# A change to a kernel

A Trainium2 kernel in raw Bass. Each change is traced through the code before it is run; then its result is given, and at the end why.

## The inputs

From the reference program:

~~~python
D_MODEL = 1024
BATCH = 1
SEQ = 256
DEPTH = 2
DEC_BATCH = 8
DEC_SEQ = 4
PAST_LEN = 2048
PAGE_SIZE = 128
SSD_HEAD_DIM = 64
SSD_INNER = D_MODEL
SSD_HEADS = SSD_INNER // SSD_HEAD_DIM
SSD_GROUPS = 2
SSD_HPG = SSD_HEADS // SSD_GROUPS
SSD_STATE = 128
SSD_CONV = 4
SSD_CHUNK = 128
SSD_CONV_DIM = SSD_INNER + 2 * SSD_GROUPS * SSD_STATE
SSD_IN = SSD_INNER + SSD_CONV_DIM + SSD_HEADS
RWKV_HEAD_DIM = 64
RWKV_DIM = D_MODEL
RWKV_HEADS = RWKV_DIM // RWKV_HEAD_DIM
RWKV_DECAY_LORA = 64
RWKV_A_LORA = 64
RWKV_GATE_LORA = 128
RWKV_IN = 3 * RWKV_DIM + RWKV_DECAY_LORA + RWKV_A_LORA + RWKV_GATE_LORA
RWKV_LN_EPS = 64e-5
MLA_HEADS = 8
MLA_NOPE = 128
MLA_ROPE = 64
MLA_QK = MLA_NOPE + MLA_ROPE
MLA_V = 128
MLA_Q_RANK = 512
MLA_KV_RANK = 256
MLA_IN = MLA_Q_RANK + MLA_KV_RANK + MLA_ROPE
MLA_OUT = MLA_HEADS * MLA_V
ROPE_BASE = 10000.0
Q_BLOCK = 128
IN_DIM = SSD_IN + RWKV_IN + MLA_IN
N_BRANCH = 3
D_FF = 2816
FFN_CONV = 3
NORM_EPS = 1e-6
~~~

The reference program's inputs, by name, type and shape:

~~~text
x_prompt: float32 [1, 256, 1024]
x_sample: float32 [8, 4, 1024]
cache_kv_latent: float32 [2, 160, 128, 256]
cache_k_rope: float32 [2, 160, 128, 64]
page_table: int32 [8, 16]
state_ssm: float32 [2, 8, 16, 64, 128]
state_ssm_conv: float32 [2, 8, 3, 1536]
state_rwkv: float32 [2, 8, 16, 64, 64]
state_rwkv_shift: float32 [2, 8, 3328]
state_ffn_conv: float32 [2, 8, 2, 5632]
norm_mix_g: float32 [2, 1024]
w_in: float32 [2, 1024, 6736]
ssd_conv_w: float32 [2, 4, 1536]
ssd_conv_b: float32 [2, 1536]
ssd_dt_bias: float32 [2, 16]
ssd_a_log: float32 [2, 16]
ssd_d: float32 [2, 16]
ssd_norm_g: float32 [2, 1024]
rwkv_shift_mu: float32 [2, 3328]
rwkv_w0: float32 [2, 1024]
rwkv_w_up: float32 [2, 64, 1024]
rwkv_a0: float32 [2, 1024]
rwkv_a_up: float32 [2, 64, 1024]
rwkv_g_up: float32 [2, 128, 1024]
rwkv_k_k: float32 [2, 1024]
rwkv_k_a: float32 [2, 1024]
rwkv_r_k: float32 [2, 16, 64]
rwkv_ln_g: float32 [2, 1024]
rwkv_ln_b: float32 [2, 1024]
mla_q_a_g: float32 [2, 512]
mla_w_q_b: float32 [2, 512, 8, 192]
mla_kv_a_g: float32 [2, 256]
mla_w_kb: float32 [2, 256, 8, 128]
mla_w_vb: float32 [2, 256, 8, 128]
mla_q_norm_g: float32 [2, 192]
mla_k_norm_g: float32 [2, 192]
w_gate: float32 [2, 1024, 3072]
b_gate: float32 [2, 3072]
w_o_ssd: float32 [2, 1024, 1024]
w_o_rwkv: float32 [2, 1024, 1024]
w_o_mla: float32 [2, 1024, 1024]
w_out: float32 [2, 1024, 1024]
norm_ffn_g: float32 [2, 1024]
ffn_w_up: float32 [2, 1024, 5632]
ffn_conv_w: float32 [2, 3, 5632]
ffn_conv_b: float32 [2, 5632]
ffn_w_down: float32 [2, 2816, 1024]
~~~

## The kernel

This version passes the check below. Parts that the changes do not touch are left out, as marked.

~~~python
from contextlib import ExitStack
import numpy as np
import concourse.bass as bass
from concourse import mybir
F32 = mybir.dt.float32
I32 = mybir.dt.int32
F32R = mybir.dt.float32r
ALU = mybir.AluOpType
ACT = mybir.ActivationFunctionType
AX = mybir.AxisListType
ds = bass.ds
P = 128
D = 1024
DT = D // P
SEQ = 256
DEPTH = 2
NB = 8
NS = 4
NSAM = NB * NS
T = SEQ + NSAM
# ... lines 21 to 23 left out
SSD_HEADS, SSD_GROUPS, SSD_STATE = 16, 2, 128
SSD_CONV_DIM = D + 2 * SSD_GROUPS * SSD_STATE
CT = SSD_CONV_DIM // P
SSD_IN = D + SSD_CONV_DIM + SSD_HEADS
RWKV_IN = 3 * D + 256
RT = RWKV_IN // P
HEADS, NOPE, ROPE, QRANK, KVRANK = 8, 128, 64, 512, 256
QK = NOPE + ROPE
D_FF = 2816
FT = D_FF // P
# ... lines 34 to 36 left out
OFF_RWKV = SSD_IN
OFF_MLA = SSD_IN + RWKV_IN
CH = 64
RING = 3
BANK = 512
PARAM_ROWS = [
    [("norm_mix_g", 8), ("rwkv_shift_mu", 26), ("rwkv_w0", 8), ("rwkv_a0", 8), ("rwkv_k_k", 8),
     ("rwkv_k_a", 8), ("rwkv_r_k", 8), ("rwkv_ln_g", 8), ("rwkv_ln_b", 8), ("b_gate", 24),
     ("norm_ffn_g", 8)],
    [("ssd_conv_w", 48), ("ssd_conv_b", 12), ("ssd_norm_g", 8), ("mla_q_a_g", 4),
     ("mla_kv_a_g", 2), ("ffn_conv_b", 44)],
# ... lines 48 to 50 left out
PCOL = {}
# ... lines 52 to 54 left out
        PCOL[_name] = (_t * P + _at, _n)
# ... lines 56 to 60 left out
CCOL = {}
# ... lines 62 to 69 left out
        at, n = CCOL[name]
# ... lines 71 to 91 left out
    inv = np.float32(10000.0) ** (-np.arange(32, dtype=np.float32) / np.float32(32))
    cos, sin = np.zeros((P, 96), np.float32), np.zeros((P, 96), np.float32)
    for n, (first, rows) in enumerate(TOK):
# ... lines 95 to 120 left out
    def __init__(self, eng, sem, base=0):
        self.eng, self.sem, self.base, self.n = eng, sem, base, 0
# ... lines 123 to 129 left out
    def col(self, name, j=0, n=None, rows=P):
        at, width = CCOL[name]
        return self.const[0:rows, at + j:at + (width if n is None else j + n)]
    def par(self, name, j=0, n=1):
        at, width = PCOL[name]
        return self.params[:, at + j:at + j + n]
# ... lines 136 to 139 left out
        sp = " ".join(names)
        first = f"(l {names[0]})" if names else "l"
        return s.rearrange(f"l {sp} -> {first} {' '.join(names[1:])}")
class Stage:
# ... lines 144 to 152 left out
    def sem(self, name):
        s = self.nc.alloc_semaphore(name + self.tag)
        self.sems.append(s)
        return s
    def sb(self, name, shape, dt=F32):
        return self.ctx.enter_context(self.nc.sbuf_tensor(name + self.tag, shape, dt))
    def ps(self, name, shape, dt=F32):
        return self.ctx.enter_context(self.nc.psum_tensor(name + self.tag, shape, dt))
    def block(self):
        return self.nc.Block(no_gpsimd_drain=True)
# ... lines 163 to 178 left out
def load_x(nc, k):
    with Stage(nc) as st:
        x_tm = st.sb("x_tm", [P, 3, D])
        banks = st.ps("x_banks", [P, 8, BANK])
        loaded, transposed, copied = st.sem("x_loaded"), st.sem("x_transposed"), st.sem("x_copied")
        with st.block() as block:
            @block.sync
            def _(sp):
                sp.dma_start(k.const[:, :], k.d["const"]).then_inc(loaded, 16)
                sp.dma_start(x_tm[:, 0:2, :], k.d["x_prompt"].rearrange("o (n p) d -> p (o n) d", p=P)).then_inc(loaded, 16)
                sp.dma_start(x_tm[0:NSAM, 2, :], k.d["x_sample"].rearrange("b t d -> (b t) d")).then_inc(loaded, 16)
            @block.tensor
            def _(pe):
                pe.wait_ge(loaded, 48)
                for d in range(DT):
                    for n, (first, rows) in enumerate(TOK):
                        last = nc.tensor.transpose(banks[:, d, first:first + rows],
                                                   x_tm[0:rows, n, d * P:(d + 1) * P], k.col("ident", 0, rows, rows))
                    last.then_inc(transposed, 1)
            @block.vector
            def _(dve):
# ... lines 200 to 305 stand in the diff
    at = (turn * RING + slot) * width + first_col
    sp.dma_start(ring[:, slot, :].rearrange("p (t n) -> p t n", n=width),
                 w[:, ds(at, width)].rearrange("(t p) n -> p t n", p=P)).then_inc(loaded[slot], 16)
def round_unit(nc, act, ring, heads, loaded, multiplied, rounded, turn, slot, first, per=16, tiles=DT * 2):
    act.wait_ge(loaded[slot], (turn + 1) * per)
    if not first:
        act.wait_ge(multiplied, (turn - 1) * RING + (slot + 1))
    nc.scalar.copy(heads[:, slot, 0:tiles * P], ring[:, slot, 0:tiles * P]).then_inc(rounded, 1)
def rest_unit(ops, eng, ring, heads, rests, rounded, split, turn, slot, tiles=DT * 2):
    eng.wait_ge(rounded, turn * RING + (slot + 1))
    ops.tensor_tensor(rests[:, slot, 0:tiles * P], ring[:, slot, 0:tiles * P],
                            heads[:, slot, 0:tiles * P].bitcast(F32), ALU.subtract).then_inc(split, 1)
def product(nc, out, wh, wl, xh, xl, start, stop):
    nc.tensor.matmul(out, wh, xh, start=start, stop=False)
    nc.tensor.matmul(out, wh, xl, start=False, stop=False)
    return nc.tensor.matmul(out, wl, xh, start=False, stop=stop)
def ahead(turn, slot):
# ... lines 323 to 423 stand in the diff
        wa_up = st.sb("wa_up", [P, D])
        g_up = st.sb("g_up", [P, D])
# ... lines 426 to 432 left out
        banks = st.ps("prep_banks", [P, 8, BANK])
# ... lines 434 to 442 left out
        summed, before, to_end = st.sem("decay_sums_ready"), st.sem("sum_before_ready"), st.sem("sum_to_end_ready")
# ... lines 444 to 447 left out
            def _(sp):
                sp.dma_start(wa_up[0:64, :], k.ldram("rwkv_w_up")).then_inc(up_in, 16)
                sp.dma_start(wa_up[64:128, :], k.ldram("rwkv_a_up")).then_inc(up_in, 16)
                sp.dma_start(g_up[:, :], k.ldram("rwkv_g_up")).then_inc(up_in, 16)
# ... lines 452 to 509 left out
                nc.gpsimd.tensor_tensor(rk[:, :, :], rk[:, :, :], bc(k.par("rwkv_r_k", 0, DT), T), ALU.mult).then_inc(bonus_in, 1)
# ... lines 511 to 566 left out
        Ln = st.sb("L_level", [P, 4, 4, P])
# ... lines 568 to 580 left out
        banks = st.ps("tile_banks", [P, 8, BANK])
        S = k.Sbd
        made, kept = st.sem("pair_products_made"), st.sem("pair_products_kept")
# ... lines 584 to 629 left out
                        last = nc.tensor.transpose(banks[:, q, i * P:(i + 1) * P], Ln[:, q, i, :], k.col("ident"))
# ... lines 631 to 698 left out
                        last = nc.tensor.transpose(banks[:, 6 + t // 4, t % 4 * P:(t % 4 + 1) * P], S[:, t, :], k.col("ident"))
# ... lines 700 to 755 left out
                    nc.vector.tensor_tensor(X[:, q, :, :], Ln[:, q, :, :], m("ident"), ALU.add).then_inc(x_kept, 1)
                    dve.wait_ge(z_made, q + 1)
                    nc.vector.tensor_tensor(Y[:, q, :, :], bank(q), m("ident"), ALU.add).then_inc(y_kept, 1)
# ... lines 759 to 788 left out
                def _(sp):
                    sp.wait_ge(st_kept, 2)
                    sp.dma_start(k.ldram("p_rwkv").rearrange("o (t h) v k -> (o h v) t k", h=2), state_rows[:, :, :]).then_inc(st_out, 16)
                    sp.wait_ge(st_out, 16)
def rwkv_norm(nc, k):
    with Stage(nc) as st:
        y, sq = st.sb("y_centred", [P, 2, D]), st.sb("y_squares", [P, 2, D])
        mean, var = st.sb("head_mean", [P, 2, 16]), st.sb("head_var", [P, 2, 16])
        banks = st.ps("y_banks", [P, 4, BANK])
        centred, squared, summed, inverse, normed, turned, step = (st.sem(n) for n in (
            "y_centred", "y_squared", "squares_summed", "inverse_root", "y_normed", "y_turned", "dve_step"))
# ... lines 800 to 838 left out
                        last = nc.tensor.transpose(banks[:, 2 * n + t // 4, t % 4 * P:(t % 4 + 1) * P], y[:, n, t * P:(t + 1) * P], k.col("ident"))
# ... lines 840 to 843 left out
        ring = st.sb("mla_w", [P, 4, DT, 256])
        heads, rests = st.sb("mla_w_heads", [P, 2, DT, 256], F32R), st.sb("mla_w_rests", [P, 2, DT, 256], F32R)
        sq = st.sb("mla_sq", [P, 6, T])
        inv = st.sb("mla_inv", [P, 2, T])
# ... lines 848 to 850 left out
        banks = st.ps("mla_banks", [P, 8, BANK])
        loaded = [st.sem(f"weights_loaded{i}") for i in range(4)]
        rounded, split, kv_in = st.sem("weights_rounded"), st.sem("weights_split"), st.sem("w_kb_w_vb_loaded")
        made, kept, squared = st.sem("products_made"), st.sem("products_kept"), st.sem("squared")
        summed, inverse, scaled = st.sem("summed"), st.sem("inverse_root"), st.sem("scaled")
        turned, lat_kept, step = st.sem("transposed"), st.sem("latent_rows_ready"), st.sem("dve_step")
        rotated, back, back_kept, stored = st.sem("rotated"), st.sem("kpe_turned_back"), st.sem("kpe_T_ready"), st.sem("stored")
# ... lines 858 to 892 left out
                        last = nc.tensor.matmul(banks[:, n, 0:T], k.col("ones"), sq[:, t, :], start=t == t0, stop=t == t1 - 1)
# ... lines 894 to 896 left out
                    last = nc.tensor.transpose(banks[0:rows, 2, n * ROPE:(n + 1) * ROPE], kpeT[:, first:first + rows], k.col("ident", 0, ROPE, ROPE))
# ... lines 898 to 906 left out
                    last = nc.tensor.transpose(banks[0:ROPE, 5, first:first + rows], k.kpe_tm[0:rows, n, :], k.col("ident", 0, rows, rows))
# ... lines 908 to 968 left out
        sq = st.sb("qk_sq", [P, 2, HEADS, QK])
        rot = st.sb("q_rope_products", [P, 4, HEADS, 32])
        gain = st.sb("qk_gain", [P, QK])
        ss = st.sb("qk_sumsq", [P, 2, HEADS])
        banks = st.ps("qkv_banks", [P, 8, BANK])
        loaded, made, step = st.sem("weights_loaded"), st.sem("rows_made"), st.sem("dve_step")
        q_kept, k_kept, v_kept = st.sem("q_kept"), st.sem("k_kept"), st.sem("v_kept")
        q_rope, squared, summed, inverse, normed = (st.sem(n) for n in ("q_rotated", "squared", "summed", "inverse_root", "normed"))
        turned, t_kept = st.sem("bank_turned"), st.sem("bank_kept")
# ... lines 978 to 983 left out
            def _(sp):
                sp.dma_start(w_q[:, :, :], k.ldram("mla_w_q_b").rearrange("(t p) h e -> p t (h e)", p=P)).then_inc(loaded, 16)
# ... lines 986 to 1110 left out
        rows = st.sb("sample_rows", [NSAM, 6, D])
        banks = st.ps("attn_banks", [P, 8, BANK])
        row_turned, row_kept, rows_out = st.sem("rows_turned"), st.sem("rows_kept"), st.sem("rows_stored")
# ... lines 1114 to 1116 left out
        normed, turned, t_kept, out, o_kept, step = (st.sem(n) for n in ("probs_normed", "probs_turned", "probs_T_ready", "head_made", "head_kept", "dve_step"))
# ... lines 1118 to 1120 left out
            def _(sp):
                sp.wait_ge(row_kept, 12)
                sp.dma_start(k.d["scratch_vec"].rearrange("t n d -> t n d"), rows[:, :, :]).then_inc(rows_out, 16)
                sp.wait_ge(rows_out, 16)
# ... lines 1125 to 1141 left out
                            last = nc.tensor.transpose(banks[0:NSAM, 6 + g % 2, i * P:(i + 1) * P], k.samT[:, g // 2, 4 * (g % 2) + i, :], k.col("ident"))
# ... lines 1143 to 1149 left out
                        last = nc.tensor.transpose(banks[:, 2 + b, j * P:(j + 1) * P], s[:, b, j * P:(j + 1) * P], k.col("ident"))
# ... lines 1151 to 1229 left out
        sq = st.sb("new_key_sq", [NSAM, HEADS * NOPE])
# ... lines 1231 to 1233 left out
        banks = st.ps("absorb_banks", [P, 8, BANK])
        turned, t_kept, made, qa_kept = st.sem("kb_turned"), st.sem("kb_T_kept"), st.sem("qa_made"), st.sem("qa_kept")
# ... lines 1236 to 1239 left out
            def _(sp):
                sp.dma_start(k.pages[:, :], k.d["page_table"].rearrange("b (o n) -> o (b n)", o=1)).then_inc(page_in, 16)
                sp.wait_ge(page_in, 16)
# ... lines 1243 to 1308 left out
def rwkv_sample_pool(nc, k, pool, step):
# ... lines 1310 to 1314 left out
    R, W, K, V, KK, KKA = range(6)
# ... lines 1316 to 1410 left out
            def _(pool):
                pool.wait_ge(rows_back, 16 * (6 * NB + 1))
                assert rwkv_sample_pool(nc, k, pool, pool_step) == POOL_STEPS
# ... lines 1414 to 1616 left out
            def _(act):
                act.wait_ge(v_ready, 1)
                nc.scalar.activation(stat2[:, :], stat2[:, :], ACT.Ln, bias=k.col("rwkv_eps"), scale=1.0 / 64).then_inc(inverse, 1)
                act.wait_ge(inverse, 1)
                nc.scalar.activation(stat2[:, :], stat2[:, :], ACT.Exp, scale=-0.5).then_inc(inverse, 1)
# ... lines 1622 to 1630 left out
            def _(pe):
                pe.wait_ge(back, 16)
                for t in range(DT):
                    last = nc.tensor.transpose(bank[:, t * NSAM:(t + 1) * NSAM], rows[:, t * P:(t + 1) * P], k.col("ident", 0, NSAM, NSAM))
                last.then_inc(turned, 1)
def ssd_project(nc, k):
    G, NZ, NU = 2, 4, 10
# ... lines 1638 to 1976 left out
            def _(sp):
                for b in range(NB):
                    sp.dma_start(k.ldram("s_ssm")[b:b + 1].rearrange("b (t h) p n -> (b h p) t n", h=2), k.ssm_nat[:, b, :, :]).then_inc(h_out, 16)
                sp.wait_ge(h_out, 16 * NB)
# ... lines 1981 to 1997 left out
            def _(dve):
                dve.wait_ge(inverse, 3)
                for d in range(DT):
                    nc.vector.scalar_tensor_tensor(k.yT[:, d, :], k.yT[:, d, :], k.par("ssd_norm_g", d), inv[:, d // 4, :], ALU.mult, ALU.mult)
def merge(nc, k):
    N = 3 * DT
    NU = N + DT // 2
    wg = k.ldram("w_gate")
    with Stage(nc) as st:
# ... lines 2007 to 2017 left out
        with st.block() as block:
# ... lines 2019 to 2078 left out
            def _(dve):
# ... lines 2080 to 2088 left out
                for u in range(N):
# ... lines 2090 to 2098 left out
                    ps = banks[:, 2 * (u % 4) + 1, 0:T]
# ... lines 2100 to 2112 left out
def ffn(nc, k):
    W = 2 + SEQ + NB * (2 + NS)
    HT, ND = FT // 2, 2 * DT
    wu = k.ldram("ffn_w_up")
    with Stage(nc) as st:
# ... lines 2118 to 2125 stand in the diff
        rows = st.sb("conv_last_rows", [2 + 2 * NB, 3, BANK])
        banks = st.ps("ffn_banks", [P, 8, BANK])
        loaded = [st.sem(f"weights_loaded{r}") for r in range(RING)]
        rounded, split, act_rounded, act_split = (st.sem(n) for n in ("weights_rounded", "weights_split", "product_rounded", "product_split"))
        made, freed, convolved, silu_done, unit_done = (st.sem(n) for n in ("unit_made", "unit_evacuated", "unit_convolved", "silu_ready", "unit_done"))
# ... lines 2131 to 2136 stand in the diff
        last2 = last_T[:, :, :].rearrange("p (g t) c -> p g t c", g=2)
        state2 = k.fconv_T[:, :, :].rearrange("p (g t) c -> p g t c", g=2)
        with st.block() as block:
            @block.sync
            def _(sp):
                def unit(i, r, first):
# ... lines 2143 to 2156 left out
            def _(pool):
                def unit(i, r, first):
                    rest_unit(nc.gpsimd, pool, ring, heads, rests, rounded, split, i, r)
                rounds(pool, FT, RING, unit)
                for u in range(FT, FT + ND):
# ... lines 2162 to 2167 stand in the diff
                        pe.wait_ge(freed, (i - 1) * RING + r + 1)
                    for g in range(2):
                        for t in range(DT):
# ... lines 2171 to 2196 left out
            def _(act):
                def silu(u, r):
                    act.wait_ge(convolved, u + 1)
                    nc.scalar.activation(gate[:, r, 0:W - 2], acc[:, r, 0, 0:W - 2], ACT.Silu).then_inc(silu_done, 1)
                def round_product(u, r):
                    act.wait_ge(unit_done, u + 1)
# ... lines 2203 to 2209 stand in the diff
                    if isinstance(i, int) and u + 2 >= FT:
                        heads_of(*ahead(i, r), tiles=HT)
                    else:
# ... lines 2213 to 2216 left out
                    src = banks[:, 2 * r:2 * r + 2, :]
# ... lines 2218 to 2229 left out
                for u in range(FT, FT + ND):
# ... lines 2231 to 2233 left out
                    if 0 <= q < 11:
# ... lines 2235 to 2240 left out
                        act.dma_start(k.ldram("p_ffn_conv").rearrange("o j c -> (o j) c")[:, c], rows[0:2, q % 3, :]).then_inc(stored[q % 3], 16)
                        act.dma_start(k.ldram("s_ffn_conv").rearrange("b j c -> (b j) c")[:, c], rows[2:2 + 2 * NB, q % 3, :]).then_inc(stored[q % 3], 16)
                for r in range(3):
                    act.wait_ge(stored[r], 32 * len(range(r, 11, 3)))
            @block.vector
# ... lines 2246 to 2251 stand in the diff
                    one = (slice(None), ds(u, 1), slice(None))
                    nc.vector.tensor_tensor(al[one].rearrange("p o t -> p (o t)"), prod[:, r, :],
                                            ah[one].bitcast(F32).rearrange("p o t -> p (o t)"), ALU.subtract).then_inc(act_split, 1)
# ... lines 2255 to 2259 left out
                def unit(i, r, first):
# ... lines 2261 to 2268 left out
                    for j in range(3):
                        for g in range(2):
                            at = PCOL["ffn_conv_w01"][0] + j * 2 * FT if j < 2 else PCOL["ffn_conv_w2"][0]
                            tap = k.params[:, ds(u + (at + g * FT), 1)]
                            bias = k.params[:, ds(u + (PCOL["ffn_conv_b"][0] + g * FT), 1)]
# ... lines 2274 to 2295 left out
def store_x(nc, k):
    with Stage(nc) as st:
        x_tm = st.sb("x_tm", [P, 3, D])
        banks = st.ps("x_banks", [P, 6, BANK])
        turned, kept, stored = st.sem("x_turned"), st.sem("x_rows_ready"), st.sem("x_stored")
        with st.block() as block:
            @block.tensor
            def _(pe):
                for n, (first, rows) in enumerate(TOK):
                    for d in range(DT):
                        last = nc.tensor.transpose(banks[0:rows, 2 * n + d // 4, d % 4 * P:(d % 4 + 1) * P], k.xT[:, d, first:first + rows], k.col("ident"))
                    last.then_inc(turned, 1)
            @block.vector
            def _(dve):
                for n, (first, rows) in enumerate(TOK):
                    dve.wait_ge(turned, n + 1)
                    nc.vector.tensor_copy(x_tm[0:rows, n, :], banks[0:rows, 2 * n:2 * n + 2, :].rearrange("p a n -> p (a n)")).then_inc(kept, 1)
            @block.sync
            def _(sp):
                sp.wait_ge(kept, 3)
# ... lines 2316 to 2337 stand in the diff
            rwkv_prepare(nc, k)
            k.Sbd = sb("state_T", [P, DT, P])
# ... lines 2340 to 2371 left out
        with ExitStack() as sd:
# ... lines 2373 to 2375 left out
            k.ssm_T, k.ssm_nat = sb("prompt_ssm_T", [P, D]), sb("ssm_native", [P, NB, DT, P])
            zero(nc, k.ssm_T)
            for tile in range(3):
# ... lines 2379 to 2385 stand in the diff
        with st.block() as block:
            @block.vector
            def _(dve):
                nc.vector.memset(buf[:, :], 0.0)
def hybrid_trunk(nc, dram):
    k = Kit(nc, dram)
    with ExitStack() as ctx:
        def sb(name, shape, dt=F32):
            return ctx.enter_context(nc.sbuf_tensor(name, shape, dt))
# ... lines 2395 to 2445 left out
~~~

## The check

Each version is built for the chip and then run in the instruction-level simulator with its race detector on. The run must end, and the outputs must be finite and agree with the reference within bounds. A version can fail by a data race, a semaphore race, a deadlock, NaN or inf, wrong values, a read of memory that it has not written, or a refusal by the build. The simulator fills memory that was never written with NaN and refuses most reads of bytes that still belong to an earlier tile.

## Change 1, to the kernel above

~~~diff
--- before.py
+++ after.py
@@ -200,106 +200,6 @@
                 for d in range(DT):
                     dve.wait_ge(transposed, d + 1)
                     nc.vector.tensor_copy(k.xT[:, d, :], banks[:, d, 0:T]).then_inc(copied, 1)
-def load_params(nc, k):
-    with Stage(nc) as st:
-        rows = st.sb("param_rows", [P, 4, P])
-        shift_rows = st.sb("shift_rows", [NB, RWKV_IN])
-        sconv_rows = st.sb("sconv_rows", [NB * 3, SSD_CONV_DIM])
-        fconv_rows = st.sb("fconv_rows", [NB * 2, 2 * D_FF])
-        banks = st.ps("param_banks", [P, 5, BANK])
-        params_in, states_in = st.sem("param_rows_loaded"), st.sem("state_rows_loaded")
-        small_in = st.sem("broadcast_rows_loaded")
-        transposed, copied = st.sem("param_bank_transposed"), st.sem("params_copied")
-        n_dma = sum(len(t) for t in PARAM_ROWS)
-        with st.block() as block:
-            @block.sync
-            def _(sp):
-                for t, group in enumerate(PARAM_ROWS):
-                    at = 0
-                    for name, n in group:
-                        if name == "ffn_conv_w01":
-                            src = k.ldram("ffn_conv_w")[0:2, :].rearrange("j (t p) -> (j t) p", p=P)
-                        elif name == "ffn_conv_w2":
-                            src = k.ldram("ffn_conv_w")[2:3, :].rearrange("j (t p) -> (j t) p", p=P)
-                        elif name == "ssd_conv_w":
-                            src = k.ldram(name).rearrange("j (t p) -> (j t) p", p=P)
-                        elif name == "rwkv_r_k":
-                            src = k.ldram(name).rearrange("(t h) d -> t (h d)", h=2)
-                        else:
-                            src = k.ldram(name).rearrange("(t p) -> t p", p=P)
-                        sp.dma_start(rows[at:at + n, t, :], src).then_inc(params_in, 16)
-                        at += n
-                sp.dma_start(shift_rows[:, :], k.ldram("state_rwkv_shift")).then_inc(states_in, 16)
-                sp.dma_start(sconv_rows[:, :], k.ldram("state_ssm_conv").rearrange("b j c -> (b j) c")).then_inc(states_in, 16)
-                sp.dma_start(fconv_rows[:, :], k.ldram("state_ffn_conv").rearrange("b j c -> (b j) c")).then_inc(states_in, 16)
-            @block.scalar
-            def _(act):
-                for buf, name in ((k.dt_bias, "ssd_dt_bias"), (k.a_log, "ssd_a_log"), (k.ssd_d, "ssd_d"),
-                                  (k.q_gain, "mla_q_norm_g"), (k.k_gain, "mla_k_norm_g")):
-                    act.dma_start(buf[:, :], k.d[name][ds(k.layer, 1), :].to_broadcast([P, buf.shape[1]])).then_inc(small_in, 16)
-                act.wait_ge(transposed, 1)
-                for t, group in enumerate(PARAM_ROWS):
-                    n = sum(x[1] for x in group)
-                    nc.scalar.copy(k.params[:, t * P:t * P + n], banks[:, 0, t * P:t * P + n]).then_inc(copied, 1)
-                act.wait_ge(transposed, 2)
-                nc.scalar.copy(k.shift_T[:, :, :], banks[:, 1, 0:RT * NB]).then_inc(copied, 1)
-                act.wait_ge(small_in, 80)
-            @block.tensor
-            def _(pe):
-                pe.wait_ge(params_in, 16 * n_dma)
-                for t, group in enumerate(PARAM_ROWS):
-                    n = sum(x[1] for x in group)
-                    last = nc.tensor.transpose(banks[:, 0, t * P:t * P + n], rows[0:n, t, :], k.col("ident", 0, n, n))
-                last.then_inc(transposed, 1)
-                pe.wait_ge(states_in, 48)
-                for bank, src, n, w, t0 in ((1, shift_rows, RT, NB, 0), (2, sconv_rows, CT, 3 * NB, 0),
-                                            (3, fconv_rows, FT, 2 * NB, 0), (4, fconv_rows, FT, 2 * NB, FT)):
-                    for t in range(n):
-                        last = nc.tensor.transpose(banks[:, bank, t * w:(t + 1) * w],
-                                                   src[:, (t0 + t) * P:(t0 + t + 1) * P], k.col("ident", 0, w, w))
-                    last.then_inc(transposed, 1)
-            @block.vector
-            def _(dve):
-                dve.wait_ge(transposed, 3)
-                nc.vector.tensor_copy(k.sconv_T[:, :, :], banks[:, 2, 0:CT * 24]).then_inc(copied, 1)
-                dve.wait_ge(transposed, 4)
-                nc.vector.tensor_copy(k.fconv_T[:, 0:FT, :], banks[:, 3, 0:FT * 16]).then_inc(copied, 1)
-                dve.wait_ge(transposed, 5)
-                nc.vector.tensor_copy(k.fconv_T[:, FT:2 * FT, :], banks[:, 4, 0:FT * 16]).then_inc(copied, 1)
-def rms_norm(nc, k, src, gain, heads, rests):
-    with Stage(nc) as st:
-        sq = st.sb("norm_sq", [P, DT, T])
-        inv = st.sb("norm_inv", [P, T])
-        total = st.ps("norm_total", [P, BANK])
-        squared, summed, inverse, scaled, rounded = (st.sem(n) for n in (
-            "squared", "squares_summed", "inverse_root_ready", "norm_scaled", "norm_rounded"))
-        with st.block() as block:
-            @block.scalar
-            def _(act):
-                for d in range(DT):
-                    nc.scalar.activation(sq[:, d, :], src[:, d, :], ACT.Square).then_inc(squared, 1)
-                act.wait_ge(summed, 1)
-                nc.scalar.activation(inv[:, :], total[:, 0:T], ACT.Ln, bias=k.col("eps"), scale=1.0 / D).then_inc(inverse, 1)
-                act.wait_ge(inverse, 1)
-                nc.scalar.activation(inv[:, :], inv[:, :], ACT.Exp, scale=-0.5).then_inc(inverse, 1)
-                for d in range(DT):
-                    act.wait_ge(scaled, d + 1)
-                    nc.scalar.copy(heads[:, d, :], sq[:, d, :]).then_inc(rounded, 1)
-            @block.tensor
-            def _(pe):
-                for d in range(DT):
-                    pe.wait_ge(squared, d + 1)
-                    last = nc.tensor.matmul(total[:, 0:T], k.col("ones"), sq[:, d, :], start=d == 0, stop=d == DT - 1)
-                last.then_inc(summed, 1)
-            @block.vector
-            def _(dve):
-                dve.wait_ge(inverse, 2)
-                for d in range(DT):
-                    nc.vector.scalar_tensor_tensor(sq[:, d, :], src[:, d, :], k.par(gain, d), inv[:, :],
-                                                   ALU.mult, ALU.mult).then_inc(scaled, 1)
-                for d in range(DT):
-                    dve.wait_ge(rounded, d + 1)
-                    nc.vector.tensor_tensor(rests[:, d, :], sq[:, d, :], heads[:, d, :].bitcast(F32), ALU.subtract)
 def load_unit(sp, k, ring, loaded, split, w, first_col, width, turn, slot, first):
     if not first:
         sp.wait_ge(split, (turn - 1) * RING + slot + 1)
@@ -323,101 +223,6 @@
     if slot + 2 < RING:
         return turn, slot + 2, isinstance(turn, int) and turn == 0
     return turn + 1, slot + 2 - RING, False
-def rwkv_project(nc, k):
-    G, N = 2, RT // 2
-    W = 1 + SEQ + NB * (NS + 1)
-    w = k.ldram("w_in")
-    with Stage(nc) as st:
-        ring = st.sb("w_ring", [P, RING, DT * G * P])
-        heads, rests = st.sb("w_heads", [P, RING, DT * G * P], F32R), st.sb("w_rests", [P, RING, DT * G * P], F32R)
-        raw = st.sb("u_padded", [P, RING, G, W])
-        diff = st.sb("shift_diff", [P, G, T])
-        last_T = st.sb("last_u", [P, RT, 1 + NB])
-        last_rows = st.sb("last_u_rows", [1 + NB, RWKV_IN])
-        banks = st.ps("u_banks", [P, 8, BANK])
-        loaded = [st.sem(f"weights_loaded{r}") for r in range(RING)]
-        multiplied, evacuated, mixed = st.sem("unit_multiplied"), st.sem("unit_evacuated"), st.sem("unit_mixed")
-        rounded, split = st.sem("weights_rounded"), st.sem("weights_split")
-        padded, diffed, kept = st.sem("pads_zero"), st.sem("diff_ready"), st.sem("last_tokens_kept")
-        turned, rows_out, stored = st.sem("last_transposed"), st.sem("last_rows_ready"), st.sem("last_stored")
-        sample = raw[:, :, :, 1 + SEQ:W].rearrange("p r g (b s) -> p r g b s", s=NS + 1)
-        with st.block() as block:
-            @block.sync
-            def _(sp):
-                rounds(sp, N, RING, lambda i, r, first: load_unit(
-                    sp, k, ring, loaded, split, w, OFF_RWKV, G * P, i, r, first))
-                sp.wait_ge(rows_out, 7)
-                sp.dma_start(k.ldram("p_rwkv_shift"), last_rows[0:1, :]).then_inc(stored, 16)
-                sp.dma_start(k.ldram("s_rwkv_shift"), last_rows[1:1 + NB, :]).then_inc(stored, 16)
-                sp.wait_ge(stored, 32)
-            @block.tensor
-            def _(pe):
-                def unit(i, r, first):
-                    pe.wait_ge(split, i * RING + (r + 1))
-                    if not first:
-                        pe.wait_ge(evacuated, (i - 1) * RING + r + 1)
-                    for g in range(G):
-                        for t in range(DT):
-                            c = slice((t * G + g) * P, (t * G + g + 1) * P)
-                            last = product(nc, banks[:, 2 * r + g, 0:T], heads[:, r, c], rests[:, r, c],
-                                           k.hh[:, t, :], k.hl[:, t, :], t == 0, t == DT - 1)
-                    last.then_inc(multiplied, 1)
-                rounds(pe, N, RING, unit)
-                pe.wait_ge(kept, 2 * N)
-                for t in range(RT):
-                    last = nc.tensor.transpose(banks[0:1 + NB, t // 4, t % 4 * P:(t % 4 + 1) * P], last_T[:, t, :], k.col("ident"))
-                    if t % 4 == 3 or t == RT - 1:
-                        last.then_inc(turned, 1)
-            @block.scalar
-            def _(act):
-                for r in range(2):
-                    round_unit(nc, act, ring, heads, loaded, multiplied, rounded, 0, r, True)
-                def unit(i, r, first):
-                    if not (isinstance(i, int) and i * RING + r + 2 >= N):
-                        round_unit(nc, act, ring, heads, loaded, multiplied, rounded, *ahead(i, r))
-                    act.wait_ge(multiplied, i * RING + r + 1)
-                    if not first:
-                        act.wait_ge(mixed, (i - 1) * RING + r + 1)
-                    nc.scalar.copy(raw[:, r, :, 1:1 + SEQ], banks[:, 2 * r:2 * r + 2, 0:SEQ])
-                    nc.scalar.copy(sample[:, r, :, :, 1:NS + 1],
-                                   banks[:, 2 * r:2 * r + 2, SEQ:T].rearrange("p g (b s) -> p g b s", s=NS)).then_inc(evacuated, 1)
-                rounds(act, N, RING, unit)
-                for q in range(7):
-                    act.wait_ge(turned, q + 1)
-                    n = min(4, RT - 4 * q) * P
-                    nc.scalar.copy(last_rows[:, q * 512:q * 512 + n], banks[0:1 + NB, q, 0:n]).then_inc(rows_out, 1)
-            @block.vector
-            def _(dve):
-                nc.vector.memset(raw[:, :, :, 0:1], 0.0).then_inc(padded, 1)
-                dve.wait_ge(padded, 1)
-                for r in range(2):
-                    rest_unit(nc.vector, dve, ring, heads, rests, rounded, split, 0, r)
-                def unit(i, r, first):
-                    u = i * RING + r
-                    if not (isinstance(i, int) and u + 2 >= N):
-                        rest_unit(nc.vector, dve, ring, heads, rests, rounded, split, *ahead(i, r)[0:2])
-                    dve.wait_ge(evacuated, u + 1)
-                    if not (first and r == 0):
-                        dve.wait_ge(mixed, u)
-                    nc.vector.tensor_copy(sample[:, r, :, :, 0], k.shift_T[:, ds(u * G, G), :]).then_inc(diffed, 1)
-                    nc.vector.tensor_tensor(diff[:, :, 0:SEQ], raw[:, r, :, 0:SEQ], raw[:, r, :, 1:SEQ + 1], ALU.subtract)
-                    nc.vector.tensor_copy(last_T[:, ds(u * G, G), 0:1], raw[:, r, :, SEQ:SEQ + 1]).then_inc(kept, 1)
-                    nc.vector.tensor_copy(last_T[:, ds(u * G, G), 1:1 + NB], sample[:, r, :, :, NS]).then_inc(kept, 1)
-                    dve.wait_ge(diffed, u * 2 + 1)
-                    nc.vector.tensor_tensor(diff[:, :, SEQ:T].rearrange("p g (b s) -> p g b s", s=NS),
-                                            sample[:, r, :, :, 0:NS], sample[:, r, :, :, 1:NS + 1],
-                                            ALU.subtract).then_inc(diffed, 1)
-                    dve.wait_ge(diffed, u * 2 + 2)
-                    for g in range(G):
-                        mu = k.params[:, ds(u * G + (PCOL["rwkv_shift_mu"][0] + g), 1)]
-                        nc.vector.scalar_tensor_tensor(k.fT[:, ds(u * G + g, 1), 0:SEQ].rearrange("p o t -> p (o t)"), diff[:, g, 0:SEQ], mu,
-                                                       raw[:, r, g, 1:SEQ + 1], ALU.mult, ALU.add)
-                        last = nc.vector.scalar_tensor_tensor(
-                            k.fT[:, ds(u * G + g, 1), SEQ:T].rearrange("p o (b s) -> p (o b) s", s=NS),
-                            diff[:, g, SEQ:T].rearrange("p (b s) -> p b s", s=NS), mu,
-                            sample[:, r, g, :, 1:NS + 1], ALU.mult, ALU.add)
-                    last.then_inc(mixed, 1)
-                rounds(dve, N, RING, unit)
 def rwkv_prepare(nc, k):
     r_f, k_f, v_f = k.fT[:, 0:8, :], k.fT[:, 8:16, :], k.fT[:, 16:24, :]
     with Stage(nc) as st:
@@ -2118,8 +1923,10 @@
         ring = st.sb("w_ring", [P, RING, 2 * DT * P])
         heads, rests = st.sb("w_heads", [P, RING, 2 * DT * P], F32R), st.sb("w_rests", [P, RING, 2 * DT * P], F32R)
         raw = st.sb("up_padded", [P, RING, 2, W])
-        acc = st.sb("conv_acc", [P, RING, 2, W])
-        gate = st.sb("up_silu", [P, RING, W])
+        work = st.sb("squares_then_conv", [P, RING * 3 * W])
+        sq = work[:, 0:DT * T].rearrange("p (d t) -> p d t", d=DT)
+        acc = work[:, 0:RING * 2 * W].rearrange("p (r g w) -> p r g w", r=RING, g=2)
+        gate = work[:, RING * 2 * W:RING * 3 * W].rearrange("p (r w) -> p r w", r=RING)
         prod = st.sb("ffn_product", [P, RING, T])
         ah, al = st.sb("ffn_act_heads", [P, FT, T], F32R), st.sb("ffn_act_rests", [P, FT, T], F32R)
         last_T = st.sb("conv_last", [P, 2 * FT, 2 + 2 * NB])
@@ -2131,6 +1938,9 @@
         step, kept, turned, rows_kept = (st.sem(n) for n in ("dve_step", "pads_zero", "rows_turned", "rows_kept"))
         stored = [st.sem(f"rows_stored{r}") for r in range(3)]
         added = st.sem("x_added")
+        squared, summed, inverse, scaled, headed, rested = (st.sem(n) for n in (
+            "squared", "squares_summed", "inverse_root_ready", "norm_scaled", "norm_headed", "norm_rested"))
+        total, inv = banks[:, 7, 0:T], prod[:, 0, :]
         sample = raw[:, :, :, 2 + SEQ:W].rearrange("p r g (b s) -> p r g b s", s=2 + NS)
         gate_s = gate[:, :, 2 + SEQ:W].rearrange("p r (b s) -> p r b s", s=2 + NS)
         acc_s = acc[:, :, :, 2 + SEQ:W].rearrange("p r g (b s) -> p r g b s", s=2 + NS)
@@ -2162,6 +1972,8 @@
                     rest_unit(nc.gpsimd, pool, ring, heads, rests, rounded, split, u // RING, u % RING, tiles=HT)
             @block.tensor
             def _(pe):
+                norm_sum(nc, k, pe, total, sq, squared, summed)
+                pe.wait_ge(rested, DT)
                 def unit(i, r, first):
                     pe.wait_ge(split, i * RING + (r + 1))
                     if not first:
@@ -2203,7 +2015,10 @@
                     nc.scalar.copy(ah[:, ds(u, 1), :].rearrange("p o t -> p (o t)"), prod[:, r, :]).then_inc(act_rounded, 1)
                 def heads_of(i, r, first, tiles=2 * DT):
                     round_unit(nc, act, ring, heads, loaded, made, rounded, i, r, first, per=32, tiles=tiles)
+                norm_squares(nc, k.xT, sq, squared)
+                norm_inverse(nc, k, act, total, inv, summed, inverse)
                 heads_of(0, 0, True)
+                norm_heads(nc, act, sq, k.hh, scaled, headed)
                 heads_of(0, 1, True)
                 def unit(i, r, first):
                     u = i * RING + r
@@ -2246,6 +2061,8 @@
             def _(dve):
                 nc.vector.memset(raw[:, :, :, 0:2], 0.0).then_inc(kept, 1)
                 dve.wait_ge(kept, 1)
+                norm_scale(nc, k, dve, k.xT, "norm_ffn_g", sq, inv, inverse, scaled)
+                norm_rests(nc, dve, sq, k.hh, k.hl, headed, rested)
                 PER = 3
                 def product_rest(u, r):
                     dve.wait_ge(act_rounded, u + 1)
@@ -2316,22 +2133,219 @@
                 sp.dma_start(k.d["y_prompt"].rearrange("o (n p) d -> p (o n) d", p=P), x_tm[:, 0:2, :]).then_inc(stored, 16)
                 sp.dma_start(k.d["y_sample"].rearrange("b t d -> (b t) d"), x_tm[0:NSAM, 2, :]).then_inc(stored, 16)
                 sp.wait_ge(stored, 32)
+def norm_squares(nc, src, sq, squared):
+    for d in range(DT):
+        nc.scalar.activation(sq[:, d, :], src[:, d, :], ACT.Square).then_inc(squared, 1)
+def norm_sum(nc, k, pe, total, sq, squared, summed):
+    for d in range(DT):
+        pe.wait_ge(squared, d + 1)
+        last = nc.tensor.matmul(total, k.col("ones"), sq[:, d, :], start=d == 0, stop=d == DT - 1, skip_group_check=True)
+    last.then_inc(summed, 1)
+def norm_inverse(nc, k, act, total, inv, summed, inverse):
+    act.wait_ge(summed, 1)
+    nc.scalar.activation(inv, total, ACT.Ln, bias=k.col("eps"), scale=1.0 / D).then_inc(inverse, 1)
+    act.wait_ge(inverse, 1)
+    nc.scalar.activation(inv, inv, ACT.Exp, scale=-0.5).then_inc(inverse, 1)
+def norm_scale(nc, k, dve, src, gain, sq, inv, inverse, scaled):
+    dve.wait_ge(inverse, 2)
+    for d in range(DT):
+        nc.vector.scalar_tensor_tensor(sq[:, d, :], src[:, d, :], k.par(gain, d), inv, ALU.mult, ALU.mult).then_inc(scaled, 1)
+def norm_heads(nc, act, sq, heads, scaled, headed):
+    for d in range(DT):
+        act.wait_ge(scaled, d + 1)
+        nc.scalar.copy(heads[:, d, :], sq[:, d, :]).then_inc(headed, 1)
+def norm_rests(nc, dve, sq, heads, rests, headed, rested):
+    for d in range(DT):
+        dve.wait_ge(headed, d + 1)
+        nc.vector.tensor_tensor(rests[:, d, :], sq[:, d, :], heads[:, d, :].bitcast(F32), ALU.subtract).then_inc(rested, 1)
+def rwkv_enter(nc, k):
+    G, N = 2, RT // 2
+    W = 1 + SEQ + NB * (NS + 1)
+    w = k.ldram("w_in")
+    with Stage(nc) as st:
+        ring = st.sb("w_ring", [P, RING, DT * G * P])
+        heads, rests = st.sb("w_heads", [P, RING, DT * G * P], F32R), st.sb("w_rests", [P, RING, DT * G * P], F32R)
+        raw = st.sb("u_padded", [P, RING, G, W])
+        diff = st.sb("shift_diff", [P, G, T])
+        last_T = st.sb("last_u", [P, RT, 1 + NB])
+        wide = st.sb("squares_then_last_rows", [P, RWKV_IN])
+        sq = wide[:, 0:DT * T].rearrange("p (d t) -> p d t", d=DT)
+        last_rows = wide[0:1 + NB, :]
+        inv = st.sb("norm_inv", [P, T])
+        rows = st.sb("param_rows", [P, 4, P])
+        shift_rows = st.sb("shift_rows", [NB, RWKV_IN])
+        sconv_rows = st.sb("sconv_rows", [NB * 3, SSD_CONV_DIM])
+        fconv_rows = k.fT[0:NB * 2, :, :].rearrange("p a b -> p (a b)")[:, 0:2 * D_FF]
+        banks = st.ps("u_banks", [P, 8, BANK])
+        loaded = [st.sem(f"weights_loaded{r}") for r in range(RING)]
+        multiplied, evacuated, mixed = st.sem("unit_multiplied"), st.sem("unit_evacuated"), st.sem("unit_mixed")
+        rounded, split = st.sem("weights_rounded"), st.sem("weights_split")
+        padded, diffed, kept = st.sem("pads_zero"), st.sem("diff_ready"), st.sem("last_tokens_kept")
+        turned, rows_out, stored = st.sem("last_transposed"), st.sem("last_rows_ready"), st.sem("last_stored")
+        total, turn_shift = banks[:, 6, 0:T], banks[:, 6, T:T + RT * NB]
+        mix_in, params_in, states_in, small_in = (st.sem(n) for n in (
+            "mix_rows_loaded", "param_rows_loaded", "state_rows_loaded", "broadcast_rows_loaded"))
+        p_turned, p_copied, s_turned, s_copied = (st.sem(n) for n in (
+            "param_rows_turned", "params_copied", "state_rows_turned", "states_copied"))
+        squared, summed, inverse, scaled, headed, rested = (st.sem(n) for n in (
+            "squared", "squares_summed", "inverse_root_ready", "norm_scaled", "norm_headed", "norm_rested"))
+        def load_rows(sp, t, sem):
+            at = 0
+            for name, n in PARAM_ROWS[t]:
+                if name == "ffn_conv_w01":
+                    src = k.ldram("ffn_conv_w")[0:2, :].rearrange("j (t p) -> (j t) p", p=P)
+                elif name == "ffn_conv_w2":
+                    src = k.ldram("ffn_conv_w")[2:3, :].rearrange("j (t p) -> (j t) p", p=P)
+                elif name == "ssd_conv_w":
+                    src = k.ldram(name).rearrange("j (t p) -> (j t) p", p=P)
+                elif name == "rwkv_r_k":
+                    src = k.ldram(name).rearrange("(t h) d -> t (h d)", h=2)
+                else:
+                    src = k.ldram(name).rearrange("(t p) -> t p", p=P)
+                sp.dma_start(rows[at:at + n, t, :], src).then_inc(sem, 16)
+                at += n
+        group_rows = [sum(x[1] for x in group) for group in PARAM_ROWS]
+        states = ((shift_rows, turn_shift, RT, NB, 0), (sconv_rows, banks[:, 4, 0:CT * 24], CT, 3 * NB, 0),
+                  (fconv_rows, banks[:, 5, 0:FT * 16], FT, 2 * NB, 0), (fconv_rows, banks[:, 3, 0:FT * 16], FT, 2 * NB, FT))
+        sample = raw[:, :, :, 1 + SEQ:W].rearrange("p r g (b s) -> p r g b s", s=NS + 1)
+        with st.block() as block:
+            @block.sync
+            def _(sp):
+                load_rows(sp, 0, mix_in)
+                sp.dma_start(shift_rows[:, :], k.ldram("state_rwkv_shift")).then_inc(states_in, 16)
+                def unit(i, r, first):
+                    load_unit(sp, k, ring, loaded, split, w, OFF_RWKV, G * P, i, r, first)
+                    if first and r == 1:
+                        sp.dma_start(sconv_rows[:, :], k.ldram("state_ssm_conv").rearrange("b j c -> (b j) c")).then_inc(states_in, 16)
+                        sp.dma_start(fconv_rows, k.ldram("state_ffn_conv").rearrange("b j c -> (b j) c")).then_inc(states_in, 16)
+                        for t in range(1, 4):
+                            load_rows(sp, t, params_in)
+                rounds(sp, N, RING, unit)
+                sp.wait_ge(rows_out, 7)
+                sp.dma_start(k.ldram("p_rwkv_shift"), last_rows[0:1, :]).then_inc(stored, 16)
+                sp.dma_start(k.ldram("s_rwkv_shift"), last_rows[1:1 + NB, :]).then_inc(stored, 16)
+                sp.wait_ge(stored, 32)
+            @block.tensor
+            def _(pe):
+                norm_sum(nc, k, pe, total, sq, squared, summed)
+                pe.wait_ge(mix_in, 16 * len(PARAM_ROWS[0]))
+                n = group_rows[0]
+                nc.tensor.transpose(banks[:, 7, 0:n], rows[0:n, 0, :], k.col("ident", 0, n, n)).then_inc(p_turned, 1)
+                pe.wait_ge(params_in, 16 * sum(len(group) for group in PARAM_ROWS[1:]))
+                for t in range(1, 4):
+                    n = group_rows[t]
+                    last = nc.tensor.transpose(banks[:, 2, t * P:t * P + n], rows[0:n, t, :], k.col("ident", 0, n, n))
+                last.then_inc(p_turned, 1)
+                pe.wait_ge(states_in, 48)
+                pe.wait_ge(inverse, 1)
+                for src, out, n, width, t0 in states:
+                    for t in range(n):
+                        last = nc.tensor.transpose(out[:, t * width:(t + 1) * width],
+                                                   src[:, (t0 + t) * P:(t0 + t + 1) * P], k.col("ident", 0, width, width))
+                    last.then_inc(s_turned, 1)
+                pe.wait_ge(rested, DT)
+                def unit(i, r, first):
+                    pe.wait_ge(split, i * RING + (r + 1))
+                    if first and r == 1:
+                        pe.wait_ge(s_copied, 4)
+                    if not first:
+                        pe.wait_ge(evacuated, (i - 1) * RING + r + 1)
+                    for g in range(G):
+                        for t in range(DT):
+                            c = slice((t * G + g) * P, (t * G + g + 1) * P)
+                            last = product(nc, banks[:, 2 * r + g, 0:T], heads[:, r, c], rests[:, r, c],
+                                           k.hh[:, t, :], k.hl[:, t, :], t == 0, t == DT - 1)
+                    last.then_inc(multiplied, 1)
+                rounds(pe, N, RING, unit)
+                pe.wait_ge(kept, 2 * N)
+                for t in range(RT):
+                    last = nc.tensor.transpose(banks[0:1 + NB, t // 4, t % 4 * P:(t % 4 + 1) * P], last_T[:, t, :], k.col("ident"))
+                    if t % 4 == 3 or t == RT - 1:
+                        last.then_inc(turned, 1)
+            @block.scalar
+            def _(act):
+                norm_squares(nc, k.xT, sq, squared)
+                norm_inverse(nc, k, act, total, inv[:, :], summed, inverse)
+                round_unit(nc, act, ring, heads, loaded, multiplied, rounded, 0, 0, True)
+                norm_heads(nc, act, sq, k.hh, scaled, headed)
+                round_unit(nc, act, ring, heads, loaded, multiplied, rounded, 0, 1, True)
+                for buf, name in ((k.dt_bias, "ssd_dt_bias"), (k.a_log, "ssd_a_log"), (k.ssd_d, "ssd_d"),
+                                  (k.q_gain, "mla_q_norm_g"), (k.k_gain, "mla_k_norm_g")):
+                    act.dma_start(buf[:, :], k.d[name][ds(k.layer, 1), :].to_broadcast([P, buf.shape[1]])).then_inc(small_in, 16)
+                def unit(i, r, first):
+                    if not (isinstance(i, int) and i * RING + r + 2 >= N):
+                        round_unit(nc, act, ring, heads, loaded, multiplied, rounded, *ahead(i, r))
+                    act.wait_ge(multiplied, i * RING + r + 1)
+                    if not first:
+                        act.wait_ge(mixed, (i - 1) * RING + r + 1)
+                    nc.scalar.copy(raw[:, r, :, 1:1 + SEQ], banks[:, 2 * r:2 * r + 2, 0:SEQ])
+                    nc.scalar.copy(sample[:, r, :, :, 1:NS + 1],
+                                   banks[:, 2 * r:2 * r + 2, SEQ:T].rearrange("p g (b s) -> p g b s", s=NS)).then_inc(evacuated, 1)
+                rounds(act, N, RING, unit)
+                act.wait_ge(small_in, 80)
+                for q in range(7):
+                    act.wait_ge(turned, q + 1)
+                    n = min(4, RT - 4 * q) * P
+                    nc.scalar.copy(last_rows[:, q * 512:q * 512 + n], banks[0:1 + NB, q, 0:n]).then_inc(rows_out, 1)
+            @block.vector
+            def _(dve):
+                nc.vector.memset(raw[:, :, :, 0:1], 0.0).then_inc(padded, 1)
+                dve.wait_ge(padded, 1)
+                dve.wait_ge(p_turned, 1)
+                nc.vector.tensor_copy(k.params[:, 0:group_rows[0]], banks[:, 7, 0:group_rows[0]]).then_inc(p_copied, 1)
+                dve.wait_ge(p_copied, 1)
+                norm_scale(nc, k, dve, k.xT, "norm_mix_g", sq, inv[:, :], inverse, scaled)
+                rest_unit(nc.vector, dve, ring, heads, rests, rounded, split, 0, 0)
+                norm_rests(nc, dve, sq, k.hh, k.hl, headed, rested)
+                dve.wait_ge(p_turned, 2)
+                for t in range(1, 4):
+                    nc.vector.tensor_copy(k.params[:, t * P:t * P + group_rows[t]], banks[:, 2, t * P:t * P + group_rows[t]])
+                for q, (dst, (src, out, n, width, t0)) in enumerate(zip((k.shift_T, k.sconv_T, k.fconv_T, k.fconv_T), states)):
+                    dve.wait_ge(s_turned, q + 1)
+                    nc.vector.tensor_copy(dst[:, t0:t0 + n, :], out.rearrange("p (t n) -> p t n", t=n)).then_inc(s_copied, 1)
+                dve.wait_ge(s_copied, 4)
+                rest_unit(nc.vector, dve, ring, heads, rests, rounded, split, 0, 1)
+                def unit(i, r, first):
+                    u = i * RING + r
+                    if not (isinstance(i, int) and u + 2 >= N):
+                        rest_unit(nc.vector, dve, ring, heads, rests, rounded, split, *ahead(i, r)[0:2])
+                    dve.wait_ge(evacuated, u + 1)
+                    if not (first and r == 0):
+                        dve.wait_ge(mixed, u)
+                    nc.vector.tensor_copy(sample[:, r, :, :, 0], k.shift_T[:, ds(u * G, G), :]).then_inc(diffed, 1)
+                    nc.vector.tensor_tensor(diff[:, :, 0:SEQ], raw[:, r, :, 0:SEQ], raw[:, r, :, 1:SEQ + 1], ALU.subtract)
+                    nc.vector.tensor_copy(last_T[:, ds(u * G, G), 0:1], raw[:, r, :, SEQ:SEQ + 1]).then_inc(kept, 1)
+                    nc.vector.tensor_copy(last_T[:, ds(u * G, G), 1:1 + NB], sample[:, r, :, :, NS]).then_inc(kept, 1)
+                    dve.wait_ge(diffed, u * 2 + 1)
+                    nc.vector.tensor_tensor(diff[:, :, SEQ:T].rearrange("p g (b s) -> p g b s", s=NS),
+                                            sample[:, r, :, :, 0:NS], sample[:, r, :, :, 1:NS + 1],
+                                            ALU.subtract).then_inc(diffed, 1)
+                    dve.wait_ge(diffed, u * 2 + 2)
+                    for g in range(G):
+                        mu = k.params[:, ds(u * G + (PCOL["rwkv_shift_mu"][0] + g), 1)]
+                        nc.vector.scalar_tensor_tensor(k.fT[:, ds(u * G + g, 1), 0:SEQ].rearrange("p o t -> p (o t)"), diff[:, g, 0:SEQ], mu,
+                                                       raw[:, r, g, 1:SEQ + 1], ALU.mult, ALU.add)
+                        last = nc.vector.scalar_tensor_tensor(
+                            k.fT[:, ds(u * G + g, 1), SEQ:T].rearrange("p o (b s) -> p (o b) s", s=NS),
+                            diff[:, g, SEQ:T].rearrange("p (b s) -> p b s", s=NS), mu,
+                            sample[:, r, g, :, 1:NS + 1], ALU.mult, ALU.add)
+                    last.then_inc(mixed, 1)
+                rounds(dve, N, RING, unit)
 def layer_program(nc, k):
-    def sb_in(scope):
-        return lambda name, shape: scope.enter_context(nc.sbuf_tensor(name, shape, F32))
-    load_params(nc, k)
-    rms_norm(nc, k, k.xT, "norm_mix_g", k.hh, k.hl)
+    def sb_in(scope, side="left"):
+        return lambda name, shape: scope.enter_context(nc.sbuf_tensor(name, shape, F32, side=side))
     with ExitStack() as lay:
-        sb = sb_in(lay)
+        rw = ExitStack()
+        k.fT = sb_in(rw)("fT", [P, RT, T])
+        rwkv_enter(nc, k)
+        sb = sb_in(lay, "right")
         k.o_rwkv = sb("o_rwkv", [P, DT, T])
         k.y_rows = k.o_rwkv[:, :, :].rearrange("p a b -> p (a b)")[:, 0:2 * D].rearrange("p (n d) -> p n d", n=2)
         k.sam_bonus, k.sam_gate = sb("sam_bonus", [P, DT, NSAM]), sb("sam_gate", [P, DT, NSAM])
         k.samT = sb("samT", [P, 6, DT, NSAM])
-        with ExitStack() as rw:
+        with rw:
             sb = sb_in(rw)
             k.gT, k.bonusT = sb("gT", [P, DT, SEQ]), sb("bonusT", [P, DT, SEQ])
-            k.fT = sb("fT", [P, RT, T])
-            rwkv_project(nc, k)
             k.alphaT, k.betaT = sb("alphaT", [P, DT, SEQ]), sb("betaT", [P, DT, SEQ])
             k.bendT, k.kendT = sb("bendT", [P, DT, SEQ]), sb("kendT", [P, DT, SEQ])
             k.chunk_decay = sb("chunk_decay", [P, DT, SEQ // CH])
@@ -2379,7 +2393,6 @@
                 ssd_tile(nc, k, tile)
             ssd_norm(nc, k)
         merge(nc, k)
-    rms_norm(nc, k, k.xT, "norm_ffn_g", k.hh, k.hl)
     ffn(nc, k)
 def zero(nc, buf):
     with Stage(nc) as st:
~~~

### Trace

1. The hunks in order, by what they alter.
 - a) `load_params` and `rms_norm` removed: their staging rows, five PSUM banks, and semaphores.
 - b) `rwkv_project` removed.
 - c) `ffn`: `acc` and `gate` become views of `work`, which also holds `sq`.
 - d) `ffn`: six norm semaphores; `total` is bank 7, `inv` is `prod[:, 0, :]`.
 - e) `ffn`: norm calls on PE, ACT and DVE.
 - f) Helpers `norm_*`, and `rwkv_enter`, which joins parameter load, norm and projection. `sq` and `last_rows` share `wide`; `fconv_rows` lies in `k.fT`; all eight PSUM banks are used.
 - g) `layer_program`: `fT` first on the left, `o_rwkv`, `sam_*`, `samT` on the right; the second `rms_norm` call goes.

2. `ffn` sizes. W = 2+256+48 = 306. `work` is 3·3·306 = 2754 floats; `acc` takes 0:1836 and `gate` 1836:2754. `sq` is 8·288 = 2304 floats and fits, over all of `acc` and part of `gate`. Bytes are 11016, as 7344+3672 before. No growth.

3. Can `acc` or `gate` be written while `sq` is still read? PE reads of `sq` end before `summed`. ACT copies `sq` to `k.hh` and increments `headed`; DVE waits for it and writes `k.hl`, incrementing `rested`. PE runs `pe.wait_ge(rested, DT)` before the first unit. The convolution into `acc` needs unit 0's product to have been evacuated, hence all 8 `rested`. The SiLU into `gate` waits `convolved`. Closed by the `rested` wait.

4. `inv` in `prod[:, 0, :]` is 288 wide, equal to T. ACT writes Ln, waits `inverse` 1, then Exp; DVE waits `inverse` 2. Unit 0's product reaches `prod` only after DVE's rests, and `norm_scale` precedes them. Bank 7 is read by ACT before `inverse` 1, and PE's next writes come after `rested` 8. Neither shared region is exposed.

5. `ffn` waiting order. ACT: squares, `summed`, slot 0 heads (needs only the load), `norm_heads` (needs `scaled`), slot 1 heads. DVE: `inverse` 2, scale, `headed`. GpSimd waits `rounded`. PE: `squared`, then `rested`, then `split`. Each wait is met by an instruction with no dependence on the waiter's later instructions. `norm_ffn_g` comes from `k.params`, written in `rwkv_enter`. No cycle.

6. Helper semantics. `norm_scale` overwrites `sq` only after `inverse` 2, which implies `summed`, so PE has finished reading. `norm_rests` reads what DVE itself wrote: the Trainium skill's Vector page warns that program order alone does not make this read safe. Here `headed` d+1 follows ACT's wait on `scaled` d+1, so a semaphore chain covers it.

7. `rwkv_enter` space. Weights: 3·24576 = 73728; `raw` 3·2·297·4 = 7128; `diff` 2304; `last_T` 936; `wide` 13312; `inv` 1152; `rows` 2048; `shift_rows` 13312; `sconv_rows` 6144; `fT` 29952. Sum 150016. The removed project stage held 73728+7128+2304+936+13312+29952 = 127360, plus `o_rwkv` 9216, `sam_*` 2048, `samT` 6144, `gT` and `bonusT` 16384: 161152. The new peak is lower. Of the layer tensors, `rows`, `shift_rows` and `sconv_rows` are concurrent only with `fT`.

8. Stack order. `rw` is entered by `enter_context` before `with rw:`; an ExitStack permits that. `fT` is the lowest left tensor of the layer and `gT` follows it; the right tensors belong to `lay`. The `rwkv_enter` stage closes before either is added. Each side frees last-in-first-out as far as printed. Lines in the scope are left out, so their allocations are not judged.

9. PSUM map. `total` is bank 6, 0:288; `turn_shift` is bank 6, 288:496, under 512. Group 0 parameters go to bank 7 with 8+26+7·8+24+8 = 122 columns; groups 1 to 3 go to bank 2 from column 128. sconv: bank 4, 288 columns. fconv: banks 5 and 3, 352 columns each. Units use banks 2r and 2r+1; final transposes use t//4 = 0..6.

10. Can PE write bank 6 while ACT reads the sum? `pe.wait_ge(inverse, 1)` precedes the state transposes, and Ln is the only reader of `total`. While PE writes bank 7 or 2, ACT reads bank 6, a different bank. DVE reads bank 7 while PE writes 2. DVE reads bank 6 after `s_turned` 1, when PE has moved to bank 4, then 5, then 3. No bank is shared at one time.

11. When does a product meet the staging banks? Unit 0 writes 0 and 1, untouched. Unit 1 writes 2 and 3, and `if first and r == 1: pe.wait_ge(s_copied, 4)` stands before it. The bank 2 copies carry no increment; but they precede the `s_copied` copies on DVE, whose queue the Trainium skill's PSUM page calls strict FIFO. Completion of the fourth later copy therefore covers them. Unit 2 (banks 4, 5) follows. Bank 6 is next written by the final transposes, after `kept` 26.

12. `fconv_rows`: 5632 floats inside 26·288 = 7488, on 16 partitions. Does DVE overwrite them before PE reads? The first write to `k.fT` is in DVE's unit 0, after `dve.wait_ge(s_copied, 4)`, hence after `s_turned` 4, PE's last read. The DMA landed before `states_in` 48: shift, sconv, fconv, 16 each. Every `fT` column is later written by units 0 to 12. No stale rows remain.

13. Other DMA counts. `mix_in` 16·11 = 176 matches the eleven entries of group 0. `params_in` sums groups 1 to 3 as issued; `rows` has four groups. `small_in` 80 is five transfers. Each wait is for the full total on its semaphore, so no partial increment set can satisfy it. The rows of groups 1 to 3, `sconv_rows` and `fconv_rows` are issued under `first and r == 1`, a static trip reached without waiting on `split`.

14. Data order on DVE. `norm_mix_g` is read after `p_copied` 1. `rwkv_shift_mu` is in group 0 too. `k.shift_T` is read after `s_copied` 4. State copies: `(t n) -> t n` with t = 26, 12, 22, 22 and widths 8, 24, 16, 16; destinations `t0:t0+n` are 0:26, 0:12, 0:22, 22:44. The identity is sized by `width`, matching the source partitions.

15. Startup cycle? DVE waits `p_turned` 1; PE gives it after the norm sum and `mix_in`. DVE scales, then needs `rounded` 1, which ACT makes before `norm_heads`. DVE then needs `headed`, which ACT gives from `scaled`. DVE waits `p_turned` 2 and `s_turned` 1..4, which PE reaches before `rested`. Afterwards split 2, then ACT's `ahead(0, 0)` = slot 2, already loading. Last trip: i = 4, u = 12, slot 0, skips the look-ahead. Every wait is reached.

16. `wide` reuse: ACT writes `last_rows` after `turned`, which follows `kept` 26, all products and `rested` 8, so all readers of `sq` are done. `k.hh` and `k.hl` are read by PE only after `rested` 8, each of which follows its `headed`. Closed by the same chain.

17. The removed calls leave no dangling wait: their semaphores were private to their stages. The `side=` and `skip_group_check=True` arguments rest on the builder, and the Trainium skill does not say.

18. Weighing: no fault is found. The riskiest new access is unit 1's product into banks 2 and 3 over staged parameters and states, closed by `pe.wait_ge(s_copied, 4)`; next is `fconv_rows` in `k.fT`, closed by DVE's own `s_copied` wait. The forecast is that the version passes, with the remaining doubt in the two-sided allocation and omitted lines.

Verdict before the run: it passes the check (chance of passing: 85 in 100).

### Result

The version passed the check. It also gave the right result on a Trainium2 chip.

## Why change 1 passed

A near version failed with a data race:

~~~text
PsumBankConflict: PSUM bank conflict (core 0): PE WRITE(u_banks_2) and the earlier DVE READ(u_banks_2) both use PSUM bank 7, partitions 0-31, and nothing orders them: the earlier instruction is DVE instruction #10 and engine PE is only synchronized with DVE instructions through #8.
Prior Instruction I-1140 : DVE TensorCopy wait:S[param_rows_turned_2]>=1 out=[dt.float32@params_set:[[512, 128], [1, 122]]] in=[dt.float32@u_banks_2_set+3584:[[4096, 128], [1, 122]]]  update:S[params_copied_2]++1
[cut]
~~~

From that version to this one:

~~~diff
--- before.py
+++ after.py
@@ -2235,5 +2235,5 @@
                 for t in range(1, 4):
                     n = group_rows[t]
-                    last = nc.tensor.transpose(banks[:, 7, t * P:t * P + n], rows[0:n, t, :], k.col("ident", 0, n, n))
+                    last = nc.tensor.transpose(banks[:, 2, t * P:t * P + n], rows[0:n, t, :], k.col("ident", 0, n, n))
                 last.then_inc(p_turned, 1)
                 pe.wait_ge(states_in, 48)
@@ -2300,5 +2300,5 @@
                 dve.wait_ge(p_turned, 2)
                 for t in range(1, 4):
-                    nc.vector.tensor_copy(k.params[:, t * P:t * P + group_rows[t]], banks[:, 7, t * P:t * P + group_rows[t]])
+                    nc.vector.tensor_copy(k.params[:, t * P:t * P + group_rows[t]], banks[:, 2, t * P:t * P + group_rows[t]])
                 for q, (dst, (src, out, n, width, t0)) in enumerate(zip((k.shift_T, k.sconv_T, k.fconv_T, k.fconv_T), states)):
                     dve.wait_ge(s_turned, q + 1)
~~~

The easiest place to break is PE's second batch of parameter transposes. PE transposes group 0 into bank 7 and increments `p_turned`. It then waits only for `params_in`, a DMA count, before transposing groups 1 to 3. DVE meanwhile copies `banks[:, 7, 0:group_rows[0]]`. Its increment, `p_copied`, is awaited only by DVE, so nothing holds PE back.

The line that keeps this right is the destination `banks[:, 2, t * P:t * P + n]`. In the near version it said bank 7, with the matching DVE reads. The message names that pair's read: `params_copied_2`, input offset 3584 = 7 · 512, 122 columns. PE's writes began at column 128, disjoint, yet in the same bank.

The deciding rule is in the message and in the Trainium skill's PSUM page: two engines on one bank and quadrant must be ordered, whatever the columns. The page says such a collision raises an error on the chip; no chip run of the near version is shown.

Bank 2 is free at that point. Its next PE writer is unit 1, behind `pe.wait_ge(s_copied, 4)`, which DVE satisfies only after its bank 2 copies in queue order. Bank 7 is not written by PE again in this stage: units use banks 0 to 5 and the last transposes 0 to 6.

The trace in hindsight. Step 10 decided the case with "DVE reads bank 7 while PE writes 2", the exact separation that the near version lacked; step 11 closed the reuse of bank 2. Step 18 ranked unit 1's product as riskiest, while the near run broke earlier in the same stage, at the parameter transposes. Recounts agree: 122 columns, 176 for `mix_in`, `kept` 26, 150016 against 161152 bytes. Steps 3 and 5 rested partly on left-out `ffn` lines, step 8 on left-out allocations, steps 13 and 15 on the left-out `rounds`. The pass settles that the builder takes `side=` and `skip_group_check=True`, left open in step 17. Step 11's completion order is an inference from the FIFO queue, and this run and the chip run both agree with it.

To carry over. When merged stages pack several transposes into shared PSUM banks, check for each PE write whether PE's own waits cover the other engine's last read of that bank, even where the columns are disjoint; a semaphore that only the reader awaits does not by itself hold PE back.
